# Two-layer transformer backbone with convolution, differential attention and routed experts

A Trainium2 kernel in Tile, and a series of changes to it. Each change is traced through the code, then its result is given.

Weights stream in as units of 2048 float32 columns: `Loads` issues DMAs into raw slots, and `Parts` splits each unit into a high and a low F32R tile, so that `mm3` forms a float32 product from three matmuls. The first layer runs a short convolution and a gated feed-forward, the second differential attention over 16 head and token-tile pairs followed by eight experts with two chosen per token. In the expert loop each chunk runs `up` and `act` for itself and `hidden` and `down` for the chunk before, while `spread` adds the weighted result of the previous expert to `xt`. The code order under `tc.manual_schedule()` fixes each engine's order, semaphores are generated from the recorded reads and writes, and a pool with `reuse_waits="tile"` makes a tile wait for the earlier tile on its bytes. Memory is staged: `p0` gives way to `more` at `m == 6`, and `at` and `aw` give way to `px` after attention.

## The kernel

This version passes the check below. Parts that the changes do not touch are left out, as marked.

~~~python
import math
from collections import deque
from contextlib import ExitStack
import numpy as np
import concourse.bass as bass
import concourse.tile as tile
from concourse import mybir
from concourse.masks import make_identity
from concourse._compat import with_exitstack
F32 = mybir.dt.float32
F32R = mybir.dt.float32r
BF16 = mybir.dt.bfloat16
AF = mybir.ActivationFunctionType
OP = mybir.AluOpType
AX = mybir.AxisListType
PSUM = bass.MemoryType.PSUM
P = 128
D = 1024
KT = D // P
T = 256
T2 = 2 * T
F = 2816
FT = F // P
EPS = 1e-6
U = 2048
B = U // P
GROUPS = (6, 8, 8)
ADA_PE = (0, 4)
NE = 8
NCH = FT // 2
LAM = 0.8 - 0.6 * math.exp(-0.3)
class Loads:
    def __init__(self, nc, aps, slots):
        self.nc, self.aps, self.free, self.got, self.n = nc, aps, deque(slots), {}, 0
        self.short, self.until = [], 0
    def advance(self, most=99):
        while self.free and self.n < len(self.aps) and most:
            t = self.free.popleft()
            self.nc.sync.dma_start(t, self.aps[self.n])
            self.got[self.n] = t
            self.n += 1
            most -= 1
    def take(self, n):
        return self.got[n]
    def done(self, n):
        t = self.got.pop(n)
        if all(t is not x for x in self.short) or self.n < self.until:
            self.free.append(t)
        self.advance()
class Parts:
    def __init__(self, nc, loads, engines, slots):
        self.nc, self.loads, self.engines, self.free = nc, loads, engines, deque(slots)
        self.got, self.n, self.cur, self.spent, self.left, self.holding = {}, 0, 0, [], [], False
    def pump(self, most=99):
        while self.free and self.n in self.loads.got and most:
            raw = self.loads.take(self.n)
            hi, lo = self.free.popleft()
            self.nc.scalar.copy(hi, raw)
            for engine, c in self.engines(self.n):
                engine.tensor_tensor(out=lo[:, c], in0=raw[:, c], in1=hi[:, c].bitcast(F32), op=OP.subtract)
            self.loads.done(self.n)
            self.got[self.n] = hi, lo
            self.n += 1
            most -= 1
    def unit(self):
        if not self.holding:
            self.release()
        if self.cur not in self.got:
            self.pump()
        self.spent.append(self.cur)
        self.cur += 1
        return self.got[self.cur - 1]
    def __next__(self):
        if not self.left:
            hi, lo = self.unit()
            self.left = [(hi[:, b * P:(b + 1) * P], lo[:, b * P:(b + 1) * P]) for b in reversed(range(B))]
        return self.left.pop()
    def __iter__(self):
        return self
    def release(self, most=99):
        self.holding = False
        keep = [self.spent.pop()] if self.left else []
        for n in self.spent:
            self.free.append(self.got.pop(n))
        self.spent = keep
        self.pump(most)
    def give(self, n):
        for u in self.spent[:n]:
            self.free.append(self.got.pop(u))
        self.spent = self.spent[n:]
        self.holding = bool(self.spent)
        self.pump(1)
@with_exitstack
def backbone(ctx: ExitStack, tc: tile.TileContext, i, out, stage=9):
    nc = tc.nc
    V, A, PE, PO = nc.vector, nc.scalar, nc.tensor, nc.gpsimd
    ctx.enter_context(tc.manual_schedule())
    const = ctx.enter_context(tc.tile_pool(name="const", bufs=1, reuse_waits="tile"))
    sm = ctx.enter_context(tc.tile_pool(name="sm", bufs=2, reuse_waits="tile"))
    held, temp = ExitStack(), ExitStack()
    p0 = held.enter_context(tc.tile_pool(name="p0", bufs=1, reuse_waits="tile"))
    tp = temp.enter_context(tc.tile_pool(name="tp", bufs=1, reuse_waits="tile"))
    def raw_slots(pool, n, name):
        return [pool.tile([P, U], F32, name=f"{name}{k}") for k in range(n)]
    def part_slots(pool, n, name):
        return [(pool.tile([P, U], F32R, name=f"{name}h{k}"), pool.tile([P, U], F32R, name=f"{name}l{k}")) for k in range(n)]
    units = [i["w0"][u] for u in range(49)] + [i["w1"][u] for u in range(16)]
    for e in range(NE):
        for c in range(NCH):
            units += [i["moe"][e, 3 * c], i["moe"][e, 3 * c + 1]]
            if e or c:
                e0, c0 = (e, c - 1) if c else (e - 1, NCH - 1)
                units.append(i["moe"][e0, 3 * c0 + 2])
    units.append(i["moe"][NE - 1, 3 * NCH - 1])
    ada_slots = raw_slots(const, 2, "ra")
    raws = raw_slots(const, 3, "rw")
    loads = Loads(nc, units, raws)
    def engines(u):
        if u >= 69:
            return [(V, slice(0, 1664)), (PO, slice(1664, U))]
        pool = u < 12 or 12 < u < 49 and u % 2 and u != 17 or u == 59 or u > 60
        return [(PO if pool else V, slice(None))]
    slots = part_slots(const, 3, "w")
    parts = Parts(nc, loads, engines, slots)
    aloads = Loads(nc, [i["ada"][l, u] for l in range(2) for u in range(24)], ada_slots)
    def mm3(ps, wh, wl, xh, xl, first, last):
        PE.matmul(ps, wh, xh, start=first, stop=False)
        PE.matmul(ps, wh, xl, start=False, stop=False)
        PE.matmul(ps, wl, xh, start=False, stop=last)
    def mm(ps, w, hi, lo, c=slice(None)):
        w = iter(w)
        for k in range(len(hi)):
            mm3(ps, *next(w), hi[k][:, c], lo[k][:, c], k == 0, k == len(hi) - 1)
    def half(s):
        return slice(s * T, (s + 1) * T)
    early = ExitStack()
    ctxp = early.enter_context(tc.tile_pool(name="ctxp", bufs=1, side="right", reuse_waits="tile"))
    cb = ctxp.tile([P, 2, D], F32, name="cb")
    cbf = cb.rearrange("p s d -> p (s d)")
    cT = p0.tile([P, KT, 2], F32, name="cT")
    xall = [pool.tile([P, KT, T], F32, name=f"x{n}") for n, pool in (("l", const), ("c", ctxp))]
    X = [[x[:, k] for k in range(KT)] for x in xall]
    adab = p0.tile([P, 2, 48], F32, name="adab")
    gain = p0.tile([P, 4, KT], F32, name="gain")
    convw = p0.tile([P, 3, KT], F32, name="convw")
    ones = const.tile([P, P], F32, name="ones")
    V.memset(ones, 1.0 / D)
    eps = const.tile([P, 1], F32, name="eps")
    V.memset(eps, EPS)
    one = const.tile([1, P], F32, name="one")
    V.memset(one, 1.0)
    ident = const.tile([P, P], F32, name="ident")
    make_identity(nc, ident)
    qkg = p0.tile([P, P], F32, name="qkg")
    rope = p0.tile([P, 2, 2, 2, 64], F32, name="rope")
    subg = const.tile([P, 1], F32, name="subg")
    nlam = const.tile([P, 1], F32, name="nlam")
    def attention_constants(p):
        nc.gpsimd.dma_start(qkg, i["qkg"].to_broadcast([P, P]))
        nc.gpsimd.dma_start(subg, i["subg"])
        tab = p.tile([P, 2, 2, 64], F32, name="tab")
        nc.gpsimd.dma_start(tab, i["rope"])
        lp = p.tile([P, 4, 64], F32, name="lp")
        nc.gpsimd.dma_start(lp.rearrange("p a d -> p (a d)"), i["lam"].to_broadcast([P, 256]))
        yield
        qg = [qkg[:, :64], qkg[:, 64:]]
        for q in range(2):
            V.tensor_tensor(out=rope[:, q, 0], in0=tab[:, 0], in1=qg[q][:, None].to_broadcast([P, 2, 64]), op=OP.mult)
            g4 = qg[q].rearrange("p (r b j) -> p r b j", r=2, b=2)
            for t in range(2):
                o4 = rope[:, q, 1, t].rearrange("p (r b j) -> p r b j", r=2, b=2)
                t4 = tab[:, 1, t].rearrange("p (r b j) -> p r b j", r=2, b=2)
                for b in range(2):
                    V.tensor_tensor(out=o4[:, :, b], in0=t4[:, :, b], in1=g4[:, :, 1 - b], op=OP.mult)
        V.tensor_scalar(subg, subg, 1.0 - LAM, None, op0=OP.mult)
        ld = p.tile([P, 2], F32, name="ld")
        for a in range(2):
            junk = p.tile([P, 64], F32, name="ljunk")
            V.scalar_tensor_tensor(junk, lp[:, 2 * a], 1.0, lp[:, 2 * a + 1], op0=OP.mult, op1=OP.mult, accum_out=ld[:, a:a + 1])
        A.activation(ld, ld, AF.Exp)
        V.tensor_tensor(out=nlam, in0=ld[:, 1:2], in1=ld[:, 0:1], op=OP.subtract)
        V.tensor_scalar(nlam, nlam, -LAM, None, op0=OP.add)
        yield
    def ada(l, u, ns=2, psp=None, between=None):
        raw = aloads.take(24 * l + u)
        m = const.tile([P, 2, 2], F32, name=f"mod{l}_{u}")
        if psp is not None:
            ps = psp.tile([2, T], F32, name="st")
            for k in range(KT):
                PE.matmul(ps, cT[:, k], raw[:, k * T:(k + 1) * T], start=k == 0, stop=k == KT - 1)
            if between is not None:
                between()
            row = tp.tile([2, T], F32, name="row")
            A.copy(row, ps)
            src = psp.tile([P, 2, 2], F32, name="st")
            for a in range(2):
                PE.transpose(src[:, a], row[:, a * P:(a + 1) * P], ident[:2, :2])
        else:
            src = m
            for a in range(2):
                for s in range(ns):
                    junk = tp.tile([P, D], BF16, name="junk")
# ... lines 203 to 205 left out
        V.tensor_tensor(out=m[:, :, :ns], in0=src[:, :, :ns],
                        in1=adab[:, l, 2 * u:2 * u + 2, None].to_broadcast([P, 2, ns]), op=OP.add)
        if u % 12 < 8:
            g = gain[:, 2 * l + u // 12, u % 12:u % 12 + 1]
            V.tensor_scalar(m[:, 1, :ns], m[:, 1, :ns], 1.0, g, op0=OP.add, op1=OP.mult)
        return m
    class Squares:
        def __init__(self):
            self.acc, self.sq = None, None
        def put(self, x):
            new = tp.tile([P, T], F32, name="sq", bufs=4)
            A.activation(new, x, AF.Square)
            self.sum()
            self.sq = new
        def sum(self):
            if self.sq is not None:
                if self.acc is not None:
                    V.tensor_tensor(out=self.sq, in0=self.acc, in1=self.sq, op=OP.add)
                self.acc, self.sq = self.sq, None
            return self.acc
    def rstd(acc, s, ps, scale=1.0):
        PE.matmul(ps, ones, acc.sum(), start=True, stop=True)
        rs = tp.tile([P, T], F32, name=f"rs{s}")
        A.activation(rs, ps, AF.Sqrt, bias=eps, scale=scale)
        V.reciprocal(rs, rs)
        return rs
    def modulate(jobs):
        todo = deque()
        def low(k, s, t, m, hi, lo, pool):
            h, l = hi[:, half(s)].bitcast(F32), lo[:, half(s)]
            if pool:
                PO.tensor_tensor(out=l, in0=t, in1=h, op=OP.subtract)
            else:
                V.scalar_tensor_tensor(l, t, m[:, 0, s:s + 1], h, op0=OP.add, op1=OP.subtract)
        for k, s, rs, m, hi, lo, pool in jobs:
            t = tp.tile([P, T], F32, name=f"mt{int(pool)}", bufs=2 if pool else 3)
# ... lines 242 to 252 left out
    def gated(ps, k, g, s):
        V.scalar_tensor_tensor(X[s][k], ps, g[:, k % 2, s:s + 1], X[s][k], op0=OP.mult, op1=OP.add)
    nc.sync.dma_start(cT, i["cT"])
    start = ExitStack()
    pn = start.enter_context(tc.tile_pool(name="start", bufs=1, side="right", reuse_waits="tile"))
    crow = pn.tile([1, 2 * D], F32, name="crow")
# ... lines 259 to 274 left out
    psc = pss.enter_context(tc.tile_pool(name="psc", bufs=1, space=PSUM, reuse_waits="tile"))
    sps = pss.enter_context(tc.tile_pool(name="pss", bufs=1, space=PSUM, reuse_waits="tile"))
    ps = [psc.tile([P, T2], F32, name=f"cb{n}") for n in range(4)]
# ... lines 278 to 284 left out
    rs.append(rstd(accs[0], 0, sps.tile([P, T], F32, name="st")))
    for k in range(KT):
        accs[1].put(X[1][k])
    ms = [ada(0, 0, 2, sps, lambda: rs.append(rstd(accs[1], 1, sps.tile([P, T], F32, name="st1"))))]
# ... lines 289 to 292 left out
    psp = l0.enter_context(tc.tile_pool(name="ps0", bufs=7, space=PSUM, reuse_waits="tile"))
    sps = l0.enter_context(tc.tile_pool(name="ps0s", bufs=1, space=PSUM, reuse_waits="tile"))
    def bank():
        return psp.tile([P, T2], F32, name="mm")
    def st():
        return sps.tile([P, T], F32, name="st")
    ah = [p0.tile([P, T2], F32R, name=f"ah{k}") for k in range(KT)]
    al = [p0.tile([P, T2], F32R, name=f"al{k}") for k in range(KT)]
# ... lines 301 to 311 left out
    with tc.tile_pool(name="sc", bufs=1, reuse_waits="tile") as pc:
        yp = [pc.tile([P, 2, T + 2], F32, name=f"yp{n}") for n in range(2)]
        for y in yp:
            PO.memset(y, 0.0)
        uh = [pc.tile([P, T2], F32R, name=f"uh{k}") for k in range(KT)]
        ul = [pc.tile([P, T2], F32R, name=f"ul{k}") for k in range(KT)]
        consts = attention_constants(pc)
        next(consts)
        def conv(j, cg, xv, bg):
            y = yp[j % 2]
            c = tp.tile([P, T2], F32, name="cs")
# ... lines 323 to 325 left out
            t = tp.tile([P, 2, T], F32, name="ct")
# ... lines 327 to 359 left out
            def norm(s):
                rs = rstd(acc[s], s, st())
                return [(k, s, rs, mods[k], ah[k], al[k], k % 4 == 3) for k in range(KT)]
            def add(f, m, s):
                gated(f[:, :T], m, gates[m // 2], s)
                acc[s].put(X[s][m])
# ... lines 366 to 387 left out
    with tc.tile_pool(name="ffn", bufs=9, reuse_waits="tile") as hp:
        def h_tile():
            return hp.tile([P, T2], F32R, name="hh"), hp.tile([P, T2], F32R, name="hl")
        def ffn_act(p1, p3, h, c):
            g = tp.tile([P, T2], F32, name="cs")[:, c]
            A.activation(g, p1, AF.Silu)
            V.tensor_tensor(out=g, in0=p3, in1=g, op=OP.mult)
            A.copy(h[0][:, c], g)
            V.tensor_tensor(out=h[1][:, c], in0=g, in1=h[0][:, c].bitcast(F32), op=OP.subtract)
# ... lines 397 to 399 left out
        for s in range(2):
            for f in range(2):
                ps = [bank()[:, :T] for _ in range(2)]
                for n in range(2):
                    mm(ps[n], ws[f][n * KT:(n + 1) * KT], ah, al, half(s))
                    if s == f == n == 0:
                        then()
# ... lines 407 to 411 left out
        for gi, n in enumerate(GROUPS):
            while len(h) < n:
                ps = [bank() for _ in range(2)]
                for a, f in enumerate(ps):
                    mm(f, w, ah, al)
                    if a == 0:
                        if len(gf) < 4:
                            gf.append(ada(0, 20 + len(gf)))
                        elif len(mod1) < 24:
                            mod1.append(ada(1, len(mod1), 2 if len(mod1) < KT else 1))
                    elif KT <= len(mod1) < 24:
                        mod1.append(ada(1, len(mod1), 1))
                h.append(h_tile())
                ffn_act(*ps, h[-1], slice(None))
            hh, hl = [x[0] for x in h], [x[1] for x in h]
            lastg = gi == len(GROUPS) - 1
            for m in range(4 if lastg else KT):
                f = bank()
                mm(f, w, hh, hl)
                for s in range(2):
                    gated(f[:, half(s)], m, gf[m // 2], s)
                    if lastg:
                        accs[s].put(X[s][m])
            h = []
        then = last_tiles(n, hh, hl, gf, accs, mod1)
    if stage == 0:
        then()
        l0.close()
        temp.close()
        held.close()
        early.close()
        for k in range(KT):
            nc.sync.dma_start(out[k][:, :T], X[0][k])
            nc.sync.dma_start(out[k][:, T:], X[1][k])
        return
    def bcast(col):
        return col.to_broadcast([P, P])
    def group(n, pr, ws, new):
        ps = [new() for _ in range(2)]
        for k in range(KT):
            if len(ws) == k // 4:
                ws.append(parts.unit())
            wh, wl = ws[k // 4]
            c = slice(k % 4 * T2, (k % 4 + 1) * T2)
# ... lines 456 to 459 left out
    for k, q0 in enumerate(group(0, 0, [], bank)):
        if k == 5:
            then()
    temp.close()
    early.close()
    on_right = ExitStack()
    moe = on_right.enter_context(tc.tile_pool(name="tm", bufs=1, side="right", reuse_waits="tile"))
    xt = moe.tile([P, 2, D], F32, name="xt")
    wr = moe.tile([P, KT, NE], F32, name="wr")
    wrg = moe.tile([P, KT, NE], F32, name="wrg")
    br = moe.tile([1, NE], F32, name="br")
    shl = moe.tile([P, NE], F32, name="shl")
    nc.gpsimd.dma_start(wr, i["router"])
    nc.gpsimd.dma_start(br, i["router_b"])
    att = ExitStack()
    pa = att.enter_context(tc.tile_pool(name="at", bufs=1, side="right", reuse_waits="tile"))
    g1row = pa.tile([P, D], F32, name="g1row")
    qT = [pa.tile([P, 4, T], F32, name=f"qT{n}") for n in range(2)]
    kT = [r.rearrange("p (j t) -> p j t", j=4) for r in ada_slots]
    flat = xall[0].rearrange("p k t -> p (k t)")
    vv = [[flat[:, t * T2:(t + 1) * T2] for t in range(4)], [pa.tile([P, T2], F32, name=f"v{t}") for t in range(4)]]
    proj = ExitStack()
    pq = proj.enter_context(tc.tile_pool(name="qkv", bufs=1, side="right", reuse_waits="tile"))
    def heads(a):
        return a.rearrange("p (h d) -> p h d", h=8)
    def qk_norm(ps, t, is_k):
        sq = pq.tile([P, T2], F32, name="qsq")
        A.activation(sq, ps, AF.Square)
        r = sm.tile([P, 8], F32, name="qr")
# ... lines 489 to 491 left out
        x = pq.tile([P, T2], F32, name="qx", bufs=4)
        V.tensor_tensor(out=heads(x), in0=heads(ps), in1=r[:, :, None].to_broadcast([P, 8, 64]), op=OP.mult)
        if t >= 2:
            PO.tensor_tensor(out=heads(x), in0=heads(x), in1=qkg[:, None, 64:].to_broadcast([P, 8, 64]), op=OP.mult)
            return x
        z = pq.tile([P, T2], F32, name="qz", bufs=2)
        xs = x.rearrange("p (h r b j) -> p h r b j", h=8, r=2, b=2)
        zs = z.rearrange("p (h r b j) -> p h r b j", h=8, r=2, b=2)
        rp = rope[:, is_k, 1, t].rearrange("p (r b j) -> p r b j", r=2, b=2)
        for r2 in range(2):
            for b in range(2):
                PO.tensor_tensor(out=zs[:, :, r2, b], in0=xs[:, :, r2, 1 - b],
                                 in1=rp[:, None, r2, b].to_broadcast([P, 8, 16]), op=OP.mult)
        y = pq.tile([P, T2], F32, name="qy", bufs=2)
        V.tensor_tensor(out=heads(y), in0=heads(x), in1=rope[:, is_k, 0, t, None].to_broadcast([P, 8, 64]), op=OP.mult)
        return x, y, z
    def qk_end(a):
        if isinstance(a, tuple):
            x, y, z = a
            V.tensor_tensor(out=x, in0=y, in1=z, op=OP.add)
            return x
        return a
    def flip(x, t, dst):
        pt = bank()
        for j in range(4):
            PE.transpose(pt[:, j * P:(j + 1) * P], x[:, j * P:(j + 1) * P], ident)
        A.copy(dst[:, :, t * P:(t + 1) * P], pt.rearrange("p (n t) -> p n t", n=4))
    def gate_row(u, row, new):
        for n in range(2):
            pt = new()
            for k in range(4):
                f = 4 * n + k
                PE.matmul(pt[:, k * P:(k + 1) * P], bcast(mod1[u + f // 2][:, f % 2, 0:1]), ident, start=True, stop=True)
            A.copy(row[:, n * T2:(n + 1) * T2], pt)
    def rows():
        for k4 in range(0, KT, 4):
# ... lines 528 to 532 left out
            yield
        gate_row(8, g1row, bank)
        yield
        pt = bank()[:, :NE]
# ... lines 537 to 545 left out
    for n, pr in order:
# ... lines 547 to 551 left out
        for k, ps in enumerate(group(n, pr, ws, bank)):
            pn_, ppr, pps = prev
            if pn_ < 4:
                if k in (1, 2):
                    xs.append(qk_norm(pps[k - 1], 2 * ppr + k - 1, pn_ > 1))
                elif k in (3, 4):
                    xs[k - 3] = qk_end(xs[k - 3])
                    flips.append((xs[k - 3], 2 * ppr + k - 3, qT[pn_] if pn_ < 2 else kT[pn_ - 2]))
            elif k in (1, 2):
                A.copy(vv[pn_ - 4][2 * ppr + k - 1], pps[k - 1])
            if k > 5 and (len(flips) > 2 or pr and n == 4):
                flip(*flips.popleft())
            if k in (3, 5) and n > 1:
                next(extra, None)
        prev = n, pr, ps
    for t in range(2):
        A.copy(vv[0][2 + t], ps[t])
    proj.close()
    l0.close()
    pss = att.enter_context(tc.tile_pool(name="pss", bufs=2, space=PSUM, reuse_waits="tile"))
    psw = att.enter_context(tc.tile_pool(name="psw", bufs=1, space=PSUM, reuse_waits="tile"))
    pso = att.enter_context(tc.tile_pool(name="pso", bufs=1, space=PSUM, reuse_waits="tile"))
    psf = att.enter_context(tc.tile_pool(name="psf", bufs=2, space=PSUM, reuse_waits="tile"))
    aw = att.enter_context(tc.tile_pool(name="aw", bufs=1, side="right", reuse_waits="tile"))
    onh, onl = (aw.tile([P, 2, 8, P], F32R, name=f"on{n}") for n in range(2))
    oo = [aw.tile([P, 8, P], F32, name=f"oo{t}") for t in range(2)]
    ss = aw.tile([P, 2, 8], F32, name="ss")
    z0 = aw.tile([P, 2, 8], F32, name="z0")
    heads16 = [(h, t) for t in range(2) for h in range(8)]
    S, E, WT = {}, {}, {}
    def scores(m):
        h, t = heads16[m]
        n, j = h // 4, h % 4
        ps = S[m] = pss.tile([P, 2, T2], F32, name="sc")
        for a in range(2):
            r = slice(64 * a, 64 * a + 64)
            PE.matmul(ps[:, a], qT[n][r, j, t * P:(t + 1) * P], kT[n][r, j], start=True, stop=True)
    def top(m):
        mx = sm.tile([P, 2], F32, name="mx")
        V.tensor_reduce(mx, S[m], axis=AX.X, op=OP.max)
        V.tensor_scalar(mx, mx, -0.125, None, op0=OP.mult)
        return mx
    def soft(m, mx):
        h, t = heads16[m]
        e = E[m] = aw.tile([P, 2, T2], F32, name="e", bufs=3)
        z1 = sm.tile([P, 1], F32, name="z1")
# ... lines 598 to 601 left out
    def weigh(m, z1):
        h, t = heads16[m]
        r = sm.tile([P, 1], F32, name="zr")
        V.reciprocal(r, z1)
        V.scalar_tensor_tensor(r, z0[:, t, h:h + 1], nlam, r, op0=OP.mult, op1=OP.mult)
        V.scalar_tensor_tensor(E[m][:, 0], E[m][:, 1], r, E[m][:, 0], op0=OP.mult, op1=OP.add)
    def turn(m):
        pt = psw.tile([P, T2], F32, name="wt")
        for b in range(4):
            PE.transpose(pt[:, b * P:(b + 1) * P], E[m][:, 0, b * P:(b + 1) * P], ident)
        WT[m] = aw.tile([P, T2], F32, name="wT", bufs=3)
        A.copy(WT[m], pt)
    def value(m):
        h, t = heads16[m]
        ps = pso.tile([P, P], F32, name="o")
        for b in range(4):
            PE.matmul(ps, WT[m][:, b * P:(b + 1) * P], vv[h // 4][b][:, h % 4 * P:(h % 4 + 1) * P], start=b == 0, stop=b == 3)
        junk = aw.tile([P, P], F32, name="ojunk")
        A.activation(junk, ps, AF.Square, accum_out=ss[:, t, h:h + 1])
        A.copy(oo[t][:, h], ps)
    def subnorm(t, h0, h1):
        c = (slice(None), t, slice(h0, h1))
        q = sm.tile([P, 8], F32, name="sq8")[:, :h1 - h0]
        V.tensor_tensor(out=q, in0=z0[c], in1=z0[c], op=OP.mult)
        V.scalar_tensor_tensor(q, q, EPS * P, ss[c], op0=OP.mult, op1=OP.add)
        A.activation(q, q, AF.Sqrt, scale=1.0 / P)
        V.reciprocal(q, q)
        V.tensor_tensor(out=oo[t][:, h0:h1], in0=oo[t][:, h0:h1], in1=q[:, :, None].to_broadcast([P, h1 - h0, P]), op=OP.mult)
    def sub_t(t, h0, h1):
        pt = psw.tile([P, T2], F32, name="wt").rearrange("p (h q) -> p h q", h=4)[:, :h1 - h0]
        for h in range(h0, h1):
            PE.transpose(pt[:, h - h0], oo[t][:, h], ident)
        A.activation(onh[:, t, h0:h1], pt, AF.Identity, scale=subg)
        V.scalar_tensor_tensor(onl[:, t, h0:h1], pt, subg, onh[:, t, h0:h1].bitcast(F32), op0=OP.mult, op1=OP.subtract)
    wo = []
    def outp(ps, t, h, ns=range(2)):
        wh, wl = wo[h // 2]
        for n in ns:
            c = slice(h % 2 * D + n * T2, h % 2 * D + (n + 1) * T2)
            mm3(ps[n], onh[:, t, h], onl[:, t, h], wh[:, c], wl[:, c], h == 0, h == 7)
    def filler():
        parts.release(1)
        parts.holding = True
        ws = []
        for pr in range(2):
            for k, ps in enumerate(group(5, pr, ws, lambda: psf.tile([P, T2], F32, name="mm"))):
# ... lines 648 to 650 left out
            for t in range(2):
                A.copy(vv[1][2 * pr + t], ps[t])
    def routing(p):
        iota = p.tile([P, 2, P], F32, name="iota")
        PO.iota(iota.rearrange("p a s -> p (a s)"), pattern=[[1, 2 * P]], base=1, channel_multiplier=0,
                allow_small_or_imprecise_dtypes=True)
        tri = p.tile([P, P], BF16, name="tri")
        PO.memset(tri, 1.0)
        PO.affine_select(out=tri, in_=tri, pattern=[[1, P]], compare_op=OP.is_gt, fill=0.0, base=0, channel_multiplier=-1)
        onesb = p.tile([P, P], BF16, name="onesb")
        PO.memset(onesb, 1.0)
        low = p.tile([P, NE, NE], F32, name="low")
        PO.memset(low, 1.0)
        PO.affine_select(out=low, in_=low, pattern=[[1, NE], [-1, NE]], compare_op=OP.is_gt, fill=0.0, base=0, channel_multiplier=0)
        f = {n: p.tile([P, 2, NE], F32, name=n) for n in ("lg", "rank", "posp", "gate")}
        f["sel"] = p.tile([P, 2, NE], BF16, name="sel")
        f["gt"], f["eq"] = (p.tile([P, NE, NE], F32, name=n) for n in ("gt", "eq"))
        f["ms"], f["mx"] = (p.tile([P, 2], F32, name=n) for n in ("ms", "mx"))
        f["ms2"] = p.tile([P, 2, 2], F32, name="ms2")
        f["cnt"] = p.tile([P, 1 + NE], F32, name="cnt")
        f["cnti"] = p.tile([P, 1 + NE], mybir.dt.int32, name="cnti")
        return f | {"iota": iota, "tri": tri, "onesb": onesb, "low": low}
    fill, zs = filler(), {}
    out0 = None
    more = ExitStack()
    for m in range(19):
        if m < 16:
# ... lines 678 to 691 left out
        if m == 6:
            parts.release(1)
            held.close()
            pm = more.enter_context(tc.tile_pool(name="more", bufs=1, reuse_waits="tile"))
            parts.free.extend(part_slots(pm, 1, "x"))
            parts.holding = True
            nh = [pm.tile([P, D], F32R, name=f"nh{t}") for t in range(2)]
            nl = [pm.tile([P, D], F32R, name="nl0"), None]
            small = routing(pm)
            oh = [pm.tile([P, 2, P], F32R, name=f"oh{t}") for t in range(2)]
        if m in (7, 8, 9):
            parts.pump(1)
        if m == 11:
            subnorm(0, 0, 8)
        if m == 12:
            sub_t(0, 0, 4)
        if m == 13:
            sub_t(0, 4, 8)
            wo = [parts.unit() for _ in range(4)]
            out0 = [psf.tile([P, T2], F32, name="mm") for _ in range(2)]
        if m in (14, 15, 16, 17):
            outp(out0, 0, m - 14)
        if m == 15:
            loads.free.append(flat)
            loads.advance()
        if m == 17:
            subnorm(1, 0, 6)
    subnorm(1, 6, 8)
    sub_t(1, 0, 4)
    outp(out0, 0, 4)
    outp(out0, 0, 5)
    outp(out0, 0, 6)
    outp(out0, 0, 7)
    loads.free.extend(ada_slots)
    loads.advance()
    r = small
    def residual(t, n, ps):
        c = slice(n * T2, (n + 1) * T2)
        y = aw.tile([P, T2], F32, name="wT", bufs=3)
        V.tensor_tensor(out=y, in0=ps, in1=g1row[:, c], op=OP.mult)
        V.tensor_tensor(out=xt[:, t, c], in0=xt[:, t, c], in1=y, op=OP.add)
    xf = [None, None]
    def route_x(t, n):
        pt = pss.tile([P, 2, T2], F32, name="sc")[:, 0]
        for k in range(4):
            PE.transpose(pt[:, k * P:(k + 1) * P], xt[:, t, (4 * n + k) * P:(4 * n + k + 1) * P], ident)
        if n == 0:
            xf[t] = aw.tile([P, 2, T2], F32, name="e", bufs=3)
        V.tensor_copy(xf[t][:, n], pt)
        junk = aw.tile([P, T2], F32, name="wT", bufs=3)
        A.activation(junk, xt[:, t, n * T2:(n + 1) * T2], AF.Square, accum_out=r["ms2"][:, t, n:n + 1])
    def route_n(t):
        ms = r["ms"][:, t:t + 1]
        V.tensor_tensor(out=ms, in0=r["ms2"][:, t, 0:1], in1=r["ms2"][:, t, 1:2], op=OP.add)
        A.activation(ms, ms, AF.Sqrt, bias=eps, scale=1.0 / D)
        V.reciprocal(ms, ms)
        A.activation(nh[t], xt[:, t], AF.Identity, scale=ms)
    def route_l(t):
        ms = r["ms"][:, t:t + 1]
        for n in range(2):
            c = slice(n * T2, (n + 1) * T2)
            V.scalar_tensor_tensor(nl[t][:, c], xt[:, t, c], ms, nh[t][:, c].bitcast(F32), op0=OP.mult, op1=OP.subtract)
    lps = {}
    def logits(t, n):
        if n == 0:
            lps[t] = pso.tile([P, NE], F32, name="o")
        for k in range(4 * n, 4 * n + 4):
            PE.matmul(lps[t], xf[t][:, n, k % 4 * P:(k % 4 + 1) * P], wrg[:, k], start=k == 0, stop=k == KT - 1)
    def route(t):
        lg, sel = r["lg"][:, t], r["sel"]
        V.scalar_tensor_tensor(lg, lps[t], r["ms"][:, t:t + 1], shl, op0=OP.mult, op1=OP.add)
        by, of = lg[:, None].to_broadcast([P, NE, NE]), lg[:, :, None].to_broadcast([P, NE, NE])
        V.tensor_tensor(out=r["eq"], in0=by, in1=of, op=OP.is_equal)
        V.tensor_tensor(out=r["gt"], in0=by, in1=of, op=OP.is_gt)
        V.tensor_tensor(out=r["eq"], in0=r["eq"], in1=r["low"], op=OP.mult)
        V.tensor_tensor(out=r["gt"], in0=r["gt"], in1=r["eq"], op=OP.add)
        V.tensor_reduce(r["rank"][:, t], r["gt"], axis=AX.X, op=OP.add)
        V.tensor_scalar(sel[:, t], r["rank"][:, t], 2.0, None, op0=OP.is_lt)
        pp = pso.tile([P, NE], F32, name="o")
        if t:
            PE.matmul(pp, r["onesb"], sel[:, 0], start=True, stop=False)
        PE.matmul(pp, r["tri"], sel[:, t], start=t == 0, stop=True)
        V.scalar_tensor_tensor(r["posp"][:, t], pp, 1.0, sel[:, t], op0=OP.add, op1=OP.mult)
    def onehot(t, pr, part):
        for n in range(2):
            e = 2 * pr + n
            V.tensor_scalar(oh[t][:, n], r["iota"][:, part], r["posp"][:, t, e:e + 1], None, op0=OP.is_equal)
# ... lines 779 to 781 left out
    out1 = pss.tile([P, 2, T2], F32, name="sc")
# ... lines 783 to 798 left out
            route_x(1, 0)
            onehot(0, 0, 0)
        if h == 5:
            parts.give(1)
        if h == 6:
            logits(1, 0)
    residual(1, 1, out1[1])
    if stage == 1:
        att.close()
        nc.sync.dma_start(out[0], xt[:, 0])
        nc.sync.dma_start(out[1], xt[:, 1])
        more.close()
        on_right.close()
        return
    route_x(1, 1)
    logits(1, 1)
    route_n(1)
    for _ in range(2):
        parts.give(1)
    route(1)
    onehot(1, 0, 0)
    att.close()
    fin = ExitStack()
    px = fin.enter_context(tc.tile_pool(name="px", bufs=1, side="right", reuse_waits="tile"))
    g2row = px.tile([P, D], F32, name="g2row")
    nl[1] = px.tile([P, D], F32R, name="nl1")
    route_l(1)
    def gates():
        lg, mx, sel = r["lg"], r["mx"], r["sel"]
        pp = psg.tile([P, NE], F32, name="g")
        PE.matmul(pp, r["onesb"], sel[:, 0], start=True, stop=False)
        PE.matmul(pp, r["onesb"], sel[:, 1], start=False, stop=True)
        V.tensor_copy(r["cnt"][:, 1:], pp)
        V.tensor_reduce(mx, lg, axis=AX.X, op=OP.max)
        V.tensor_tensor(out=lg, in0=lg, in1=mx[:, :, None].to_broadcast([P, 2, NE]), op=OP.subtract)
        A.activation(lg, lg, AF.Exp)
        V.tensor_tensor(out=lg, in0=lg, in1=sel, op=OP.mult)
        V.tensor_reduce(mx, lg, axis=AX.X, op=OP.add)
        V.reciprocal(mx, mx)
        V.tensor_tensor(out=r["gate"], in0=lg, in1=mx[:, :, None].to_broadcast([P, 2, NE]), op=OP.mult)
        V.tensor_reduce(r["cnt"][:, 0:1], r["cnt"][:, 1:], axis=AX.X, op=OP.max)
        V.tensor_copy(r["cnti"], r["cnt"])
    def gather():
        xs = [[px.tile([P, KT, P], F32R, name=f"xs{n}{b}", bufs=1 + n) for b in range(2)] for n in range(2)]
        late = None
        def low(x, k):
            for n in range(2):
                V.tensor_tensor(out=xs[n][1][:, k], in0=x[:, n], in1=xs[n][0][:, k].bitcast(F32), op=OP.subtract)
        for k in range(KT):
            ps = psg.tile([P, T], F32, name="g")
            for t in range(2):
                for b, src in enumerate((nh, nl)):
                    PE.matmul(ps, src[t][:, k * P:(k + 1) * P], oh[t].rearrange("p n s -> p (n s)"),
                              start=t == b == 0, stop=t == b == 1)
            x = px.tile([P, 2, P], F32, name="gx", bufs=2)
            m = mod1[12 + k]
            V.tensor_scalar(x, ps.rearrange("p (n s) -> p n s", n=2), m[:, 1, 0:1], m[:, 0, 0:1], op0=OP.mult, op1=OP.add)
            for n in range(2):
                A.copy(xs[n][0][:, k], x[:, n])
            if late is not None:
                low(*late)
            late = x, k
            if k == KT - 1:
                low(*late)
            yield xs
    def returns(pr):
        ps = psg.tile([P, 2, T], F32, name="g")
        for n in range(2):
            for t in range(2):
                PE.transpose(ps[:, n, t * P:(t + 1) * P], oh[t][:, n].bitcast(F32), ident)
        back = px.tile([P, 2, T], F32R, name="back")
        A.copy(back, ps)
        ps = psg.tile([P, 2], F32, name="g")
        for n in range(2):
            for t in range(2):
                e = 2 * pr + n
                PE.matmul(ps[:, n:n + 1], oh[t][:, n].bitcast(F32), r["gate"][:, t, e:e + 1], start=t == 0, stop=t == 1)
        gs = px.tile([P, 2], F32, name="gs", bufs=2)
        V.tensor_copy(gs, ps)
        return back, gs
    def up(ps, xs, h, w, ks=range(4)):
        for k in ks:
            c = slice(k * T2, (k + 1) * T2)
            mm3(ps, xs[0][:, 4 * h + k], xs[1][:, 4 * h + k], w[0][:, c], w[1][:, c], h == k == 0, h == 1 and k == 3)
    def act(ps):
        g = px.tile([P, T], F32, name="ga")
        A.activation(g, ps[:, :T], AF.Silu)
        V.tensor_tensor(out=g, in0=ps[:, T:], in1=g, op=OP.mult)
        return g
    def hidden(g):
        pt = pst.tile([P, T], F32, name="ht")
        for f in range(2):
            PE.transpose(pt[:, f * P:(f + 1) * P], g[:, f * P:(f + 1) * P], ident)
        hh = px.tile([P, T], F32R, name="hh")
        hl = px.tile([P, T], F32R, name="hl")
        A.copy(hh, pt)
        V.tensor_tensor(out=hl, in0=pt, in1=hh.bitcast(F32), op=OP.subtract)
        return hh, hl
    def down(y, h, w, first, last):
        for f, n in ((0, 0), (1, 0), (0, 1), (1, 1)):
            b = slice(f * P, (f + 1) * P)
            c = slice(f * D + n * T2, f * D + (n + 1) * T2)
            mm3(y[n], h[0][:, b], h[1][:, b], w[0][:, c], w[1][:, c], first and f == 0, last and f == 1)
    def weighted(y, g):
        yg, yh, yl = ([px.tile([P, T2], t, name=f"{a}{n}") for n in range(2)] for a, t in (("yg", F32), ("yh", F32R), ("yl", F32R)))
        for n in range(2):
            V.scalar_tensor_tensor(yg[n], y[n], g, g2row[:, n * T2:(n + 1) * T2], op0=OP.mult, op1=OP.mult)
        yield
        for n in range(2):
            A.copy(yh[n], yg[n])
        for n in range(2):
            V.tensor_tensor(out=yl[n], in0=yg[n], in1=yh[n].bitcast(F32), op=OP.subtract)
        yield list(zip(yh, yl))
    def spread(n, w, back):
        c = slice(n * T2, (n + 1) * T2)
        for t in range(2):
            ps = psg.tile([P, T2], F32, name="g")
            for b in range(2):
                PE.matmul(ps, back[:, t * P:(t + 1) * P], w[b], start=b == 0, stop=b == 1)
            V.tensor_tensor(out=xt[:, t, c], in0=xt[:, t, c], in1=ps, op=OP.add)
    def write(n):
        c = slice(n * T2, (n + 1) * T2)
        for t in range(2):
            nc.sync.dma_start(out[t][:, c], xt[:, t, c])
    psg = fin.enter_context(tc.tile_pool(name="psg", bufs=2, space=PSUM, reuse_waits="tile"))
    psy = fin.enter_context(tc.tile_pool(name="psy", bufs=1, space=PSUM, reuse_waits="tile"))
    psh = fin.enter_context(tc.tile_pool(name="psh", bufs=2, space=PSUM, reuse_waits="tile"))
    pst = fin.enter_context(tc.tile_pool(name="pst", bufs=2, space=PSUM, reuse_waits="tile"))
    def acc():
        return [psy.tile([P, T2], F32, name=f"y{n}") for n in range(2)]
    loads.free.extend(raw_slots(px, 2, "rp"))
    loads.advance()
    run, got, rets = gather(), {}, {}
    for k in range(3):
        got[0] = next(run)
    parts.holding = True
    last, res, parted = None, None, deque()
    for e in range(NE):
        for c in range(NCH):
            n, pr = e % 2, e // 2
            ps = psh.tile([P, T2], F32, name="h13")
            w = parts.unit()
            for k in range(4):
                if e == c == 0:
                    next(run)
                up(ps, got[pr][n], 0, w, [k])
                if k == 1 and last is not None:
                    h = hidden(last[2])
            if e == c == 0:
                next(run)
                gates()
                gate_row(20, g2row, lambda: psg.tile([P, T2], F32, name="g"))
                parts.holding = False
            w = parts.unit()
            up(ps, got[pr][n], 1, w)
            g = act(ps)
            if parted:
                spread(*parted.popleft())
            if res is not None:
                parted.extend((m, w, back) for m, w in enumerate(next(res)))
                res = None
            if last is not None:
# ... lines 961 to 963 left out
                down(y, h, parts.unit(), c0 == 0, c0 == NCH - 1)
                if c0 == NCH - 1:
                    gs = rets[e0 // 2][1][:, e0 % 2:e0 % 2 + 1]
                    back = rets[e0 // 2][0][:, e0 % 2]
                    res = weighted(y, gs)
                    next(res)
            if n == 0 and c == 4:
                rets[pr] = returns(pr)
            if n == 1 and e < NE - 1:
                if c == 1:
                    for t in range(2):
                        onehot(t, pr + 1, 0)
                    run = gather()
# ... lines 977 to 988 left out
    with tc.If(count[0] > P):
        for e in range(NE):
            with tc.If(count[1 + e] > P):
# ... lines 992 to 998 left out
                for c in range(NCH):
                    w = []
                    for u in range(3):
# ... lines 1002 to 1004 left out
                        V.tensor_tensor(out=lo, in0=raw, in1=hi.bitcast(F32), op=OP.subtract)
                        w.append((hi, lo))
                    ps = psh.tile([P, T2], F32, name="h13")
                    for u in range(2):
# ... lines 1009 to 1014 left out
        for n in range(2):
            write(n)
    fin.close()
    more.close()
    on_right.close()
def _tiles(w):
    k, m = w.shape
    return w.reshape(k // P, P, m // P, P).transpose(2, 0, 1, 3)
def _units(blocks):
    n = len(blocks) // B
    return np.ascontiguousarray(blocks.reshape(n, B, P, P).transpose(0, 2, 1, 3)).reshape(n, P, U)
def lay_out(a):
# ... lines 1027 to 1029 left out
    r["cc"] = np.concatenate([a["c"][0], a["c_ctx"]])[None]
    r["cT"] = np.ascontiguousarray(r["cc"].reshape(2, KT, P).transpose(2, 1, 0))
    pair = [g * KT + k for k in range(KT) for g in (0, 1)]
    order = pair + list(range(16, 24)) + [24 + p for p in pair] + list(range(40, 48))
# ... lines 1034 to 1039 left out
    g = np.stack([a["norm_mix_g"][0], a["norm_ffn_g"][0], a["norm_mix_g"][1], a["norm_ffn_g"][1]])
    r["gain"] = np.ascontiguousarray(g.reshape(4, KT, P).transpose(2, 0, 1))
    r["conv"] = np.ascontiguousarray(a["sc_conv_w"][0].reshape(3, KT, P).transpose(2, 0, 1))
    si = _tiles(a["sc_in_w"][0]).reshape(3, KT, KT, P, P)[[1, 2, 0]]
# ... lines 1044 to 1055 left out
    r["w1"] = np.concatenate([qkv, do])
    r["qkg"] = np.concatenate([a["da_q_norm_g"][0], a["da_k_norm_g"][0]])[None]
    r["subg"] = a["da_sub_norm_g"][0][:, None]
    r["lam"] = a["da_lambda"][0].reshape(1, 256)
# ... lines 1060 to 1072 left out
def kernel(**inputs):
# ... lines 1074 to 1077 left out
    args = {n: nc.dram_tensor(n, v.shape, mybir.dt.from_np(v.dtype), kind="ExternalInput").ap() for n, v in arrays.items()}
    y = nc.dram_tensor("y", (2, P, D), F32, kind="ExternalOutput").ap()
# ... lines 1080 to 1084 left out
~~~

## The check

Each version is built for the chip and then run in the instruction-level simulator with its race detector on. The run must end, and the outputs must be finite and agree with the reference within bounds. A version can fail by a data race (a PSUM bank conflict among them), a semaphore race, a deadlock, NaN or inf, wrong values, a read of memory that it has not written, or a refusal by the build. The simulator fills memory that was never written with NaN and refuses most reads of bytes that still belong to an earlier tile. Tile gives a tile its slot at its first write; tiles of one tag take their slots in the order in which the code first writes them, while other ready work may be reordered; a deadlock over slots is found when the kernel is built.

## Change 1, to the kernel above

~~~diff
--- before.py
+++ after.py
@@ -151,8 +151,8 @@
     V.memset(one, 1.0)
     ident = const.tile([P, P], F32, name="ident")
     make_identity(nc, ident)
-    qkg = p0.tile([P, P], F32, name="qkg")
-    rope = p0.tile([P, 2, 2, 2, 64], F32, name="rope")
+    qkg = const.tile([P, P], F32, name="qkg")
+    rope = const.tile([P, 2, 2, 2, 64], F32, name="rope")
     subg = const.tile([P, 1], F32, name="subg")
     nlam = const.tile([P, 1], F32, name="nlam")
     def attention_constants(p):
@@ -711,9 +711,6 @@
             out0 = [psf.tile([P, T2], F32, name="mm") for _ in range(2)]
         if m in (14, 15, 16, 17):
             outp(out0, 0, m - 14)
-        if m == 15:
-            loads.free.append(flat)
-            loads.advance()
         if m == 17:
             subnorm(1, 0, 6)
     subnorm(1, 6, 8)
@@ -881,7 +878,7 @@
             c = slice(k * T2, (k + 1) * T2)
             mm3(ps, xs[0][:, 4 * h + k], xs[1][:, 4 * h + k], w[0][:, c], w[1][:, c], h == k == 0, h == 1 and k == 3)
     def act(ps):
-        g = px.tile([P, T], F32, name="ga")
+        g = px.tile([P, T], F32, name="ga", bufs=2)
         A.activation(g, ps[:, :T], AF.Silu)
         V.tensor_tensor(out=g, in0=ps[:, T:], in1=g, op=OP.mult)
         return g
@@ -889,8 +886,8 @@
         pt = pst.tile([P, T], F32, name="ht")
         for f in range(2):
             PE.transpose(pt[:, f * P:(f + 1) * P], g[:, f * P:(f + 1) * P], ident)
-        hh = px.tile([P, T], F32R, name="hh")
-        hl = px.tile([P, T], F32R, name="hl")
+        hh = px.tile([P, T], F32R, name="hh", bufs=2)
+        hl = px.tile([P, T], F32R, name="hl", bufs=2)
         A.copy(hh, pt)
         V.tensor_tensor(out=hl, in0=pt, in1=hh.bitcast(F32), op=OP.subtract)
         return hh, hl
@@ -926,7 +923,7 @@
     pst = fin.enter_context(tc.tile_pool(name="pst", bufs=2, space=PSUM, reuse_waits="tile"))
     def acc():
         return [psy.tile([P, T2], F32, name=f"y{n}") for n in range(2)]
-    loads.free.extend(raw_slots(px, 2, "rp"))
+    loads.free.extend([flat] + raw_slots(px, 1, "rp"))
     loads.advance()
     run, got, rets = gather(), {}, {}
     for k in range(3):
~~~

The change moves `qkg` and `rope` to `const`, gives `ga`, `hh` and `hl` two buffers, and hands `flat` to `loads` after attention, beside one `rp` slot, instead of at `m == 15`. Two things are to be checked: whether `parts.unit()` always finds its unit loaded with `flat` joining later, and whether `const`, `more`, `at` and `aw` fit in SBUF together once `held` is closed.

`advance` pops a slot, issues `dma_start` and records `got[n]` until `free` is empty or the units run out. `pump` converts unit `self.n`, and `self.loads.done(self.n)` returns the raw slot and calls `advance` again. The three `rw` slots alone are thus refilled at every conversion, and the next number stands in `loads.got` while units remain. `parts.unit()` then needs only a free part slot, and those four are unchanged. `flat` joins once, after `att.close()`; every `value` read of `vv[0]` is issued by then, and the load waits for those reads.

`qkg` takes 512 bytes and `rope` 2048, so `const` grows from about 99.1 to 101.6 KiB. `sm` takes 0.3, `more` 32.8 and `tm` 8.6; `at` with 20 and `aw` with 42.6 bring the sum to about 205.9 KiB. The Trainium skill, "SBUF — State Buffer", leaves about 208 KiB usable. In `px` the second buffers add 3 KiB and the dropped `rp` slot removes 8, so it falls from 67.1 to 62.1 KiB, in place of the 62.6 of `at` and `aw`.

Verdict: it passes the check.

Result: the version passed the check.

## Change 2, to the kernel above

~~~diff
--- before.py
+++ after.py
@@ -137,12 +137,12 @@
     ctxp = early.enter_context(tc.tile_pool(name="ctxp", bufs=1, side="right", reuse_waits="tile"))
     cb = ctxp.tile([P, 2, D], F32, name="cb")
     cbf = cb.rearrange("p s d -> p (s d)")
-    cT = p0.tile([P, KT, 2], F32, name="cT")
+    cT = ctxp.tile([P, KT, 2], F32, name="cT")
     xall = [pool.tile([P, KT, T], F32, name=f"x{n}") for n, pool in (("l", const), ("c", ctxp))]
     X = [[x[:, k] for k in range(KT)] for x in xall]
-    adab = p0.tile([P, 2, 48], F32, name="adab")
-    gain = p0.tile([P, 4, KT], F32, name="gain")
-    convw = p0.tile([P, 3, KT], F32, name="convw")
+    adab = const.tile([P, 2, 48], F32, name="adab")
+    gain = const.tile([P, 4, KT], F32, name="gain")
+    convw = const.tile([P, 3, KT], F32, name="convw")
     ones = const.tile([P, P], F32, name="ones")
     V.memset(ones, 1.0 / D)
     eps = const.tile([P, 1], F32, name="eps")
@@ -881,7 +881,7 @@
             c = slice(k * T2, (k + 1) * T2)
             mm3(ps, xs[0][:, 4 * h + k], xs[1][:, 4 * h + k], w[0][:, c], w[1][:, c], h == k == 0, h == 1 and k == 3)
     def act(ps):
-        g = px.tile([P, T], F32, name="ga")
+        g = px.tile([P, T], F32, name="ga", bufs=2)
         A.activation(g, ps[:, :T], AF.Silu)
         V.tensor_tensor(out=g, in0=ps[:, T:], in1=g, op=OP.mult)
         return g
@@ -889,8 +889,8 @@
         pt = pst.tile([P, T], F32, name="ht")
         for f in range(2):
             PE.transpose(pt[:, f * P:(f + 1) * P], g[:, f * P:(f + 1) * P], ident)
-        hh = px.tile([P, T], F32R, name="hh")
-        hl = px.tile([P, T], F32R, name="hl")
+        hh = px.tile([P, T], F32R, name="hh", bufs=2)
+        hl = px.tile([P, T], F32R, name="hl", bufs=2)
         A.copy(hh, pt)
         V.tensor_tensor(out=hl, in0=pt, in1=hh.bitcast(F32), op=OP.subtract)
         return hh, hl
@@ -926,7 +926,7 @@
     pst = fin.enter_context(tc.tile_pool(name="pst", bufs=2, space=PSUM, reuse_waits="tile"))
     def acc():
         return [psy.tile([P, T2], F32, name=f"y{n}") for n in range(2)]
-    loads.free.extend(raw_slots(px, 2, "rp"))
+    loads.free.extend(raw_slots(px, 1, "rp"))
     loads.advance()
     run, got, rets = gather(), {}, {}
     for k in range(3):
~~~

The change moves `cT` to `ctxp` and `adab`, `gain` and `convw` to `const`, gives `ga`, `hh` and `hl` two buffers, and drops one `rp` slot. Two things are to be checked: whether every read of `cT` is issued before `early.close()`, and whether the larger `const` leaves room in SBUF for `more` and the right-side pools once `held` is closed.

`cT` is read in `ada`, by `PE.matmul(ps, cT[:, k], raw[:, k * T:(k + 1) * T], start=k == 0, stop=k == KT - 1)`. The same branch takes `row = tp.tile([2, T], F32, name="row")`, a tile of `tp`. `temp.close()` stands directly before `early.close()`, so each call on that branch is issued before `ctxp` closes. Right-side tiles that later reuse the bytes belong to pools with `reuse_waits="tile"` and wait for those matmuls.

`adab` takes 384 bytes, `gain` 128 and `convw` 96, together 608, so `const` goes from about 99.1 to 99.7 KiB. With `sm` 0.3, `more` 32.8 and `tm` 8.6 that makes 141.4 KiB. `at` and `aw` add 62.6, which gives 204.0 of the roughly 208 KiB usable. `px` holds 8 KiB in `g2row` and `nl1`, 24 in the `xs` tiles, 4 in `gx` and `back`, 12 in `weighted`, 6 in `ga`, `hh` and `hl`, 8 in `rp0` and 64 bytes in `gs`: 62.1 KiB in place of the 62.6.

Verdict: it passes the check.

Result: the version passed the check.

## Change 3, to the kernel above

~~~diff
--- before.py
+++ after.py
@@ -926,7 +926,7 @@
     pst = fin.enter_context(tc.tile_pool(name="pst", bufs=2, space=PSUM, reuse_waits="tile"))
     def acc():
         return [psy.tile([P, T2], F32, name=f"y{n}") for n in range(2)]
-    loads.free.extend(raw_slots(px, 2, "rp"))
+    loads.free.extend([flat] + raw_slots(px, 1, "rp"))
     loads.advance()
     run, got, rets = gather(), {}, {}
     for k in range(3):
~~~

The change replaces one of the two `rp` slots given to `loads.free` before the expert loop with `flat`. Two things are to be checked: whether the last reads of `vv[0]` come before a load writes `flat`, and whether `flat` stands in `loads` only once, so that no load is issued into it while an earlier unit there is still unread.

`value` reads `vv[0]` only where `h // 4` is 0, that is for entries 0 to 3 and 8 to 11 of `heads16`. The new hand-over stands behind the whole loop over `m` and behind `att.close()`, so all those reads are issued before it, and its load waits for them. That place holds.

At `m == 15` the code still runs `loads.free.append(flat)`. The four part slots then hold `wo`, units 61 to 64, the three `rw` slots hold 65 to 67, and `flat` receives unit 68. `advance` empties `free` each time, and 329 units exist, so until they run out `flat` always holds a unit that `pump` has not read; `done` returns it and `advance` refills it at once.

`loads.free.extend([flat] + raw_slots(px, 1, "rp"))` therefore appends an occupied slot. The next `advance` loads a later unit b over the unread unit a, and `got[a]` and `got[b]` name the same bytes. `A.copy(hi, raw)` for a comes after that load in the code and waits for it, so it splits b's weights as a's. Expert matmuls multiply finite but wrong blocks.

Verdict: it gives wrong values.

Result: the version gave wrong values.

~~~text
output 0 (1, 256, 1024): relative error 1.570e-01 (under 2e-2 is asked for); farthest at (0, 230, 372): 1.4045960903167725 for -1.4024759531021118
~~~

## Change 4, on top of change 2

~~~diff
--- before.py
+++ after.py
@@ -151,8 +151,8 @@
     V.memset(one, 1.0)
     ident = const.tile([P, P], F32, name="ident")
     make_identity(nc, ident)
-    qkg = p0.tile([P, P], F32, name="qkg")
-    rope = p0.tile([P, 2, 2, 2, 64], F32, name="rope")
+    qkg = const.tile([P, P], F32, name="qkg")
+    rope = const.tile([P, 2, 2, 2, 64], F32, name="rope")
     subg = const.tile([P, 1], F32, name="subg")
     nlam = const.tile([P, 1], F32, name="nlam")
     def attention_constants(p):
@@ -476,8 +476,7 @@
     g1row = pa.tile([P, D], F32, name="g1row")
     qT = [pa.tile([P, 4, T], F32, name=f"qT{n}") for n in range(2)]
     kT = [r.rearrange("p (j t) -> p j t", j=4) for r in ada_slots]
-    flat = xall[0].rearrange("p k t -> p (k t)")
-    vv = [[flat[:, t * T2:(t + 1) * T2] for t in range(4)], [pa.tile([P, T2], F32, name=f"v{t}") for t in range(4)]]
+    vv = [[pa.tile([P, T2], F32, name=f"v{n}_{t}") for t in range(4)] for n in range(2)]
     proj = ExitStack()
     pq = proj.enter_context(tc.tile_pool(name="qkv", bufs=1, side="right", reuse_waits="tile"))
     def heads(a):
@@ -573,7 +572,9 @@
     pso = att.enter_context(tc.tile_pool(name="pso", bufs=1, space=PSUM, reuse_waits="tile"))
     psf = att.enter_context(tc.tile_pool(name="psf", bufs=2, space=PSUM, reuse_waits="tile"))
     aw = att.enter_context(tc.tile_pool(name="aw", bufs=1, side="right", reuse_waits="tile"))
-    onh, onl = (aw.tile([P, 2, 8, P], F32R, name=f"on{n}") for n in range(2))
+    onx = xall[0].rearrange("p k t -> p (k t)").bitcast(F32R)
+    onh = onx.rearrange("p (t h q) -> p t h q", t=2, h=8)
+    onl = aw.tile([P, 2, 8, P], F32R, name="onl")
     oo = [aw.tile([P, 8, P], F32, name=f"oo{t}") for t in range(2)]
     ss = aw.tile([P, 2, 8], F32, name="ss")
     z0 = aw.tile([P, 2, 8], F32, name="z0")
@@ -695,8 +696,9 @@
             pm = more.enter_context(tc.tile_pool(name="more", bufs=1, reuse_waits="tile"))
             parts.free.extend(part_slots(pm, 1, "x"))
             parts.holding = True
-            nh = [pm.tile([P, D], F32R, name=f"nh{t}") for t in range(2)]
-            nl = [pm.tile([P, D], F32R, name="nl0"), None]
+            g2row = pm.tile([P, D], F32, name="g2row")
+            nh = [pm.tile([P, D], F32R, name="nh"), onx[:, :D]]
+            nl = [pm.tile([P, D], F32R, name="nl"), onx[:, D:]]
             small = routing(pm)
             oh = [pm.tile([P, 2, P], F32R, name=f"oh{t}") for t in range(2)]
         if m in (7, 8, 9):
@@ -711,9 +713,6 @@
             out0 = [psf.tile([P, T2], F32, name="mm") for _ in range(2)]
         if m in (14, 15, 16, 17):
             outp(out0, 0, m - 14)
-        if m == 15:
-            loads.free.append(flat)
-            loads.advance()
         if m == 17:
             subnorm(1, 0, 6)
     subnorm(1, 6, 8)
@@ -802,6 +801,7 @@
             parts.give(1)
         if h == 6:
             logits(1, 0)
+    gate_row(20, g2row, lambda: psf.tile([P, T2], F32, name="mm"))
     residual(1, 1, out1[1])
     if stage == 1:
         att.close()
@@ -817,11 +817,6 @@
         parts.give(1)
     route(1)
     onehot(1, 0, 0)
-    att.close()
-    fin = ExitStack()
-    px = fin.enter_context(tc.tile_pool(name="px", bufs=1, side="right", reuse_waits="tile"))
-    g2row = px.tile([P, D], F32, name="g2row")
-    nl[1] = px.tile([P, D], F32R, name="nl1")
     route_l(1)
     def gates():
         lg, mx, sel = r["lg"], r["mx"], r["sel"]
@@ -920,13 +915,17 @@
         c = slice(n * T2, (n + 1) * T2)
         for t in range(2):
             nc.sync.dma_start(out[t][:, c], xt[:, t, c])
+    fin = ExitStack()
+    att.close()
+    px = fin.enter_context(tc.tile_pool(name="px", bufs=1, side="right", reuse_waits="tile"))
     psg = fin.enter_context(tc.tile_pool(name="psg", bufs=2, space=PSUM, reuse_waits="tile"))
     psy = fin.enter_context(tc.tile_pool(name="psy", bufs=1, space=PSUM, reuse_waits="tile"))
     psh = fin.enter_context(tc.tile_pool(name="psh", bufs=2, space=PSUM, reuse_waits="tile"))
     pst = fin.enter_context(tc.tile_pool(name="pst", bufs=2, space=PSUM, reuse_waits="tile"))
     def acc():
         return [psy.tile([P, T2], F32, name=f"y{n}") for n in range(2)]
-    loads.free.extend(raw_slots(px, 1, "rp"))
+    spare = raw_slots(px, 2, "rp")
+    loads.free.extend(spare)
     loads.advance()
     run, got, rets = gather(), {}, {}
     for k in range(3):
@@ -947,7 +946,6 @@
             if e == c == 0:
                 next(run)
                 gates()
-                gate_row(20, g2row, lambda: psg.tile([P, T2], F32, name="g"))
                 parts.holding = False
             w = parts.unit()
             up(ps, got[pr][n], 1, w)
@@ -967,7 +965,7 @@
                     back = rets[e0 // 2][0][:, e0 % 2]
                     res = weighted(y, gs)
                     next(res)
-            if n == 0 and c == 4:
+            if n == 0 and c == 2:
                 rets[pr] = returns(pr)
             if n == 1 and e < NE - 1:
                 if c == 1:
~~~

The change gives `vv[0]` its own tiles, places `onh` and later `nh[1]` and `nl[1]` in `xall[0]`, builds `g2row` before `att.close()`, and calls `returns` at `c == 2`. Two things are to be checked: whether every `outp` read of `onh` precedes the writes over it in `onx`, and whether every `spread` reading the previous pair's `back` precedes the write of the new one.

`onh` fills the 2048 columns of `onx`; `nh[1]` is the half of `onh[:, 0]`, `nl[1]` that of `onh[:, 1]`. The reads for token tile 0 end with `outp(out0, 0, 7)`, and those for tile 1 are summed in `out1` before `residual(1, 1, out1[1])`. `route_n(1)` and `route_l(1)` write later and wait for them. This place holds.

Expert 1's `weighted` starts at e = 2, c = 0, and c = 1 puts two entries into `parted`. At c = 2 the first is spread, then `returns(1)` runs; the second, still reading the old `back`, is spread at c = 3. `back` has one buffer, so `A.copy(back, ps)` waits, keeping its source in one of two `g` slots.

`tc.manual_schedule()` keeps ScalarE in code order, so `A.copy(hh, pt)` of c = 3 is stuck behind it. The vector engine's `hl` subtract needs `hh` and stands ahead of `spread`'s add. `spread`'s t = 0 fills the other `g` slot, which only that add frees; t = 1 gets none. Its matmuls are the last reads of the old `back`. The circle is closed.

Verdict: it deadlocks.

Result: the version deadlocked.

~~~text
DeadlockException: Deadlock detected!
Tile back_7724 (needed by I-7725, InstTensorCopy from kernel.py::865) is waiting for a slot of tag 'back' (without tag= or offset=, a tile's tag is its name) of pool 'px' (bufs=1); all of that tag's slots are held by back_6264.
Tile g_7780 (needed by I-7781, InstMatmult from kernel.py::912) is waiting for a slot of tag 'g' (without tag= or offset=, a tile's tag is its name) of pool 'psg' (bufs=2); all of that tag's slots are held by g_7719, g_7776.
If the tiles on a line above must be live at the same time, raise bufs= for their tag or give some of them another tag.
  line 1078, in kernel: with tile.TileContext(nc) as tc:
~~~

## Change 5, on top of change 2

~~~diff
--- before.py
+++ after.py
@@ -151,8 +151,8 @@
     V.memset(one, 1.0)
     ident = const.tile([P, P], F32, name="ident")
     make_identity(nc, ident)
-    qkg = p0.tile([P, P], F32, name="qkg")
-    rope = p0.tile([P, 2, 2, 2, 64], F32, name="rope")
+    qkg = const.tile([P, P], F32, name="qkg")
+    rope = const.tile([P, 2, 2, 2, 64], F32, name="rope")
     subg = const.tile([P, 1], F32, name="subg")
     nlam = const.tile([P, 1], F32, name="nlam")
     def attention_constants(p):
@@ -889,8 +889,8 @@
         pt = pst.tile([P, T], F32, name="ht")
         for f in range(2):
             PE.transpose(pt[:, f * P:(f + 1) * P], g[:, f * P:(f + 1) * P], ident)
-        hh = px.tile([P, T], F32R, name="hh", bufs=2)
-        hl = px.tile([P, T], F32R, name="hl", bufs=2)
+        hh = px.tile([P, T], F32R, name="hh")
+        hl = px.tile([P, T], F32R, name="hl")
         A.copy(hh, pt)
         V.tensor_tensor(out=hl, in0=pt, in1=hh.bitcast(F32), op=OP.subtract)
         return hh, hl
~~~

The change moves `qkg` and `rope` from `p0` to `const` and returns `hh` and `hl` to one buffer each. Two things are to be checked: whether `const`, `more`, `at` and `aw` fit in SBUF together once `held` is closed, and whether `down` has issued its last read of `hh` and `hl` before the next `hidden` writes them.

`qkg` takes 512 bytes and `rope` 2048. The version it starts from has `const` at about 99.7 KiB, so it becomes 102.2. `sm` takes 0.3, `more` 32.8 and `tm` 8.6, together 143.9 KiB. `at` holds `g1row`, two `qT` and four `v` tiles, 20 KiB; `aw` holds 42.6 in `on0`, `on1`, `oo`, `e`, `wT` and small tiles. The sum is about 206.5 of roughly 208 KiB usable. `px` later stands in place of `at` and `aw` with 60.1 KiB, since `hh` and `hl` give back 1 KiB each. Both fit.

`hidden(last[2])` writes `hh` and `hl` at `k == 1` of a chunk, and `down(y, h, parts.unit(), c0 == 0, c0 == NCH - 1)` follows in the same chunk. Its 12 matmuls read `hh` eight times and `hl` four times. The next `hidden` belongs to the next chunk, so its `A.copy(hh, pt)` waits for matmuls already issued. The tensor engine needs the new `hh` only at the next `down`, after those matmuls, so the wait closes no circle.

Verdict: it passes the check.

Result: the version passed the check.

## Change 6, on top of change 5

~~~diff
--- before.py
+++ after.py
@@ -137,12 +137,12 @@
     ctxp = early.enter_context(tc.tile_pool(name="ctxp", bufs=1, side="right", reuse_waits="tile"))
     cb = ctxp.tile([P, 2, D], F32, name="cb")
     cbf = cb.rearrange("p s d -> p (s d)")
-    cT = ctxp.tile([P, KT, 2], F32, name="cT")
+    cT = p0.tile([P, KT, 2], F32, name="cT")
     xall = [pool.tile([P, KT, T], F32, name=f"x{n}") for n, pool in (("l", const), ("c", ctxp))]
     X = [[x[:, k] for k in range(KT)] for x in xall]
-    adab = const.tile([P, 2, 48], F32, name="adab")
-    gain = const.tile([P, 4, KT], F32, name="gain")
-    convw = const.tile([P, 3, KT], F32, name="convw")
+    adab = p0.tile([P, 2, 48], F32, name="adab")
+    gain = p0.tile([P, 4, KT], F32, name="gain")
+    convw = p0.tile([P, 3, KT], F32, name="convw")
     ones = const.tile([P, P], F32, name="ones")
     V.memset(ones, 1.0 / D)
     eps = const.tile([P, 1], F32, name="eps")
~~~

The change moves `cT` from `ctxp`, and `adab`, `gain` and `convw` from `const`, back to `p0`. Two things are to be checked: whether every read of these four tiles is issued before `held.close()` at `m == 6`, and whether the tiles of `more` that take over the bytes of `p0` wait for the last accesses there.

`cT`, `adab` and `gain` are read in `ada`. Each branch there takes a tile of `tp`, either `row` or `junk`, so every call precedes `temp.close()`. `convw` belongs to the convolution, whose `conv` stands in the `sc` block and takes `c = tp.tile([P, T2], F32, name="cs")`, also before `temp.close()`. That line comes before `qT`, `scores` and the loop over `m`, so `held.close()` at `m == 6` follows the reads.

The four tiles take 64, 384, 128 and 96 bytes, 672 in `p0`. `more` opens after `held.close()` and occupies about 32.8 KiB above `const` and `sm`, over the bytes of `p0`. Its tiles are first written by `routing` at `m == 6`, by `parts.pump(1)` at `m in (7, 8, 9)` and by later lines. Both pools carry `reuse_waits="tile"`, so such a write waits for the accesses recorded on the older tiles. Those on the four moved tiles are layer-0 and modulation instructions, issued before attention and needing nothing from `more`, so each wait on them ends. `const` meanwhile shrinks by 608 bytes, which only frees space once `held` is closed.

Verdict: it passes the check.

Result: the version passed the check.

## Change 7, on top of change 2

~~~diff
--- before.py
+++ after.py
@@ -151,8 +151,8 @@
     V.memset(one, 1.0)
     ident = const.tile([P, P], F32, name="ident")
     make_identity(nc, ident)
-    qkg = p0.tile([P, P], F32, name="qkg")
-    rope = p0.tile([P, 2, 2, 2, 64], F32, name="rope")
+    qkg = const.tile([P, P], F32, name="qkg")
+    rope = const.tile([P, 2, 2, 2, 64], F32, name="rope")
     subg = const.tile([P, 1], F32, name="subg")
     nlam = const.tile([P, 1], F32, name="nlam")
     def attention_constants(p):
~~~

The change moves `qkg` and `rope` from `p0`, which closes at `m == 6`, to `const`, which stays open to the end. Two things are to be checked: whether `const`, `more`, `at` and `aw` fit in SBUF together once `held` is closed, and whether `px`, with two buffers each for `ga`, `hh` and `hl`, fits beside the larger `const`.

`qkg` is `[P, P]` float32, 512 bytes per partition, and `rope` is 2·2·2·64 values, 2048 bytes. `const` in the version it starts from has about 99.7 KiB: 88 in raw and part slots, 8 in `xl`, the rest in `ones`, `one`, `ident`, the `mod` tiles and small ones. It becomes 102.2. `sm` takes 0.3, `more` 32.8 and `tm` 8.6, so 143.9 KiB stand below attention. `at` has 20 and `aw` 42.6 KiB, and the sum of about 206.5 stays under the roughly 208 KiB usable. Before `m == 6` the two tiles only change pools, and `const` plus `p0` keeps its sum.

`px` opens after `att.close()`, so it never stands beside `at` and `aw`. It holds `g2row` and `nl1` with 8 KiB, the `xs` tiles with 24, `gx` and `back` with 4, the six tiles of `weighted` with 12, the doubled `ga`, `hh` and `hl` with 6, `rp0` with 8 and `gs` with 64 bytes. That is 62.1 KiB, and 143.9 plus 62.1 gives 206.0 KiB.

Verdict: it passes the check.

Result: the version passed the check.

## Change 8, on top of change 7

~~~diff
--- before.py
+++ after.py
@@ -881,7 +881,7 @@
             c = slice(k * T2, (k + 1) * T2)
             mm3(ps, xs[0][:, 4 * h + k], xs[1][:, 4 * h + k], w[0][:, c], w[1][:, c], h == k == 0, h == 1 and k == 3)
     def act(ps):
-        g = px.tile([P, T], F32, name="ga", bufs=2)
+        g = px.tile([P, T], F32, name="ga")
         A.activation(g, ps[:, :T], AF.Silu)
         V.tensor_tensor(out=g, in0=ps[:, T:], in1=g, op=OP.mult)
         return g
~~~

The change returns the tag `ga`, which `act` writes and `hidden` transposes, from two buffers to one. Two things are to be checked: whether `hidden(last[2])` has issued its reads of the previous `ga` before `act` first writes the next one, and whether the wait of the `Silu` for that single slot closes no cycle among the scalar, vector and tensor engines.

`g = act(ps)` of one chunk is transposed in the next, by `h = hidden(last[2])` at `k == 1` of the first `up` loop. The next `act(ps)` comes later in that chunk, after `up(ps, got[pr][n], 1, w)`. So the two transposes that read the old `ga` are issued before `A.activation(g, ps[:, :T], AF.Silu)` first writes the new one. In the first chunk `last` is `None`, and the slot is empty.

The `Silu` now waits for both transposes. It also reads `ps`, which is complete only after the chunk's 24 `up` matmuls, and at least the 18 for k = 2, 3 and the second unit come after the transposes. Matmuls complete in program order (the Trainium skill, "TensorE: Matmul & The Clock Gate"), so the slot wait is met whenever `ps` is ready. The transposes need the finished old `ga` and one of two `ht` slots; the tile that held that slot is freed by `A.copy(hh, pt)` and the `hl` subtract of an earlier chunk. Neither needs the new `ga`, so no cycle forms among the three engines.

Verdict: it passes the check.

Result: the version passed the check.

## Change 9, on top of change 1

~~~diff
--- before.py
+++ after.py
@@ -711,6 +711,9 @@
             out0 = [psf.tile([P, T2], F32, name="mm") for _ in range(2)]
         if m in (14, 15, 16, 17):
             outp(out0, 0, m - 14)
+        if m == 15:
+            loads.free.append(flat)
+            loads.advance()
         if m == 17:
             subnorm(1, 0, 6)
     subnorm(1, 6, 8)
@@ -923,7 +926,7 @@
     pst = fin.enter_context(tc.tile_pool(name="pst", bufs=2, space=PSUM, reuse_waits="tile"))
     def acc():
         return [psy.tile([P, T2], F32, name=f"y{n}") for n in range(2)]
-    loads.free.extend([flat] + raw_slots(px, 1, "rp"))
+    loads.free.extend(raw_slots(px, 1, "rp"))
     loads.advance()
     run, got, rets = gather(), {}, {}
     for k in range(3):
~~~

The change hands `flat` to `loads` at `m == 15` again and leaves one `rp` slot, without `flat`, to be added before the expert loop. Two things are to be checked: whether every `value` read of `vv[0]` is issued before the load at `m == 15` writes `flat`, and whether `flat` enters `loads.free` by that one hand-over only.

`value` reads `vv[0]` for entries 0 to 3 and 8 to 11 of `heads16`, so entry 11 is the last. `subnorm(1, 6, 8)` directly after the loop needs `ss` and `oo` of entry 15, whose `value` therefore belongs to a trip no later than m = 18. The lines that call `value` are left out; with 16 entries in 19 trips, one per trip, it trails by at most three, and entry 11 is issued by m = 14. The kernel above hands `flat` over at the same line and passes. The load at `m == 15` stands behind it in the code and waits for its recorded reads of `xl`.

`loads.free.append(flat)` is the one line that hands `flat` over; the line before the expert loop becomes `loads.free.extend(raw_slots(px, 1, "rp"))`. After that `flat` returns only through `done`, which pops its number from `got` after `pump` has issued the copy and subtracts that read it. Seven distinct raw slots circulate: three `rw`, `flat`, two `ra` and `rp0`, each under one number. `px` keeps 62.1 KiB beside about 143.3 KiB in `const`, `sm`, `more` and `tm`, within the roughly 208 usable.

Verdict: it passes the check.

Result: the version passed the check.
